# Neighbourhood attention, differential attention and an expert-choice mixture-of-experts feed-forward block

A Trainium2 kernel in raw Bass, and a series of changes to it. Each change is traced through the code, then its result is given.

The kernel normalises 1280 token rows, then runs four jobs of neighbourhood attention and four of differential attention, and ends with an output projection, a router and a loop over 16 experts. The tensor engine multiplies many operands split into a rounded high part and a low remainder, and puts products and transposes into PSUM tensors `S`, `PT`, `O` and `G`; the scalar engine makes the high parts and exponentials, the vector engine the low parts and biases. Units alternate between `O` and `G` by parity, with `out_ready` and `out_copied` each started at 2 so that two units are in flight. The pool normalises heads, stores them to `y_d`, gathers expert tokens by `idx_n` and scatters results into `acc_d` by `idx_c`. All order between engines comes from hand-written semaphore counts, and the `Own` class keeps the pool's own count over loops.

## The inputs

The reference program's inputs, by name, type and shape:

~~~text
x_prompt: float32 [1, 1024, 1024]
x_sample: float32 [1, 256, 1024]
mix_norm_w: float32 [1, 1024]
w_in: float32 [1, 1024, 3072]
na_rpb: float32 [1, 8, 15, 31]
na_norm_w: float32 [1, 64]
t5_table: float32 [32, 4]
lambda_q1: float32 [1, 64]
lambda_k1: float32 [1, 64]
lambda_q2: float32 [1, 64]
lambda_k2: float32 [1, 64]
subln_w: float32 [1, 128]
w_out: float32 [1, 1024, 1024]
ffn_norm_w: float32 [1, 1024]
w_router: float32 [1, 1024, 16]
w_gate: float32 [1, 16, 1024, 2816]
w_up: float32 [1, 16, 1024, 2816]
w_down: float32 [1, 16, 2816, 1024]
final_norm_w: float32 [1024]
~~~

## The kernel

This version passes the check below. Parts that the changes do not touch are left out, as marked.

~~~python
import math
import numpy as np
import concourse.bass as bass
from concourse import mybir
from concourse.alu_op_type import AluOpType as ALU
F32 = mybir.dt.float32
F32R = mybir.dt.float32r
BF16 = mybir.dt.bfloat16
U32 = mybir.dt.uint32
ACT = mybir.ActivationFunctionType
AX_X = mybir.AxisListType.X
P = 128
D = 1024
KT = D // P
NPR, NSA = 1024, 256
T = NPR + NSA
TT = T // P
TPR = NPR // P
GW = 64
NA_H, NA_D, NA_KH, NA_KW = 8, 64, 8, 16
NDR, NDC = 2 * NA_KH - 1, 2 * NA_KW - 1
DF_H, DF_V = 4, 128
JOBS = 4
NE, FF = 16, 2816
FT = FF // P
CP, CS = 2 * NPR // NE, 2 * NSA // NE
CT = CP + CS
EPS = 1e-6
SCALE = 0.125
LAMBDA_INIT = 0.8 - 0.6 * math.exp(0.0)
MASKED = -1e30
BIG = 3e38
UNITS = 2 * TT
PROJ = 4
STEP = UNITS + PROJ
def na_window(t):
    if t >= TPR:
        return TPR, NSA, 7 - 2 * (t - TPR), False
    if t < 2:
        return 0, 512, 7 - 2 * t, False
    if t < 6:
        return t - 2, 576, 3, True
    return 4, 512, 3 - 2 * (t - 6), False
def na_blocks(t):
    return -(-na_window(t)[1] // P)
def na_fills(u):
    return sum(-(-na_blocks(v // 2) // 4) for v in range(u))
def df_keys(t):
    return (0, NPR) if t < TPR else (NPR, NSA)
def df_fills(t):
    return sum(2 if s < TPR else 1 for s in range(t))
NA_F, DF_F = na_fills(UNITS), df_fills(TT)
U_V0 = 0
U_QK0 = U_V0 + 2 * TT
U_NA = U_QK0 + PROJ
U_V1 = U_NA + JOBS * STEP
U_DF = U_V1 + 2 * TT
U_WO = U_DF + (JOBS - 1) * STEP + UNITS
F_X = 0
F_NA = F_X + 2 * TT
F_DF = F_NA + JOBS * NA_F
F_WO = F_DF + JOBS * DF_F
O_DF = JOBS * UNITS
W_PIECES = ([[(1024, 256)], [(1280, 256)]]
# ... lines 65 to 68 left out
NW = len(W_PIECES)
W_QKN, W_VB, W_QKD = 3, 7, 9
W_SLOT = [0, 1, 0, 0, 0, 0, 0, 1, 0, 1, 1, 1, 0, 1, 0, 1]
W_LOADS = [W_SLOT[:w + 1].count(W_SLOT[w]) for w in range(len(W_SLOT))]
GU = FT
NPC = GU + KT
PW = FT * P
NST = 6
NCV = 3
def t5_runs():
    rel = np.arange(-(NPR - 1), NPR)
    n = np.abs(rel)
    large = 8 + (np.log(np.maximum(n, 1).astype(np.float32) / np.float32(8))
                 / np.float32(math.log(16)) * np.float32(8)).astype(np.int32)
    b = np.where(rel > 0, 16, 0) + np.where(n < 8, n, np.minimum(large, 15))
    cuts = [0] + [i for i in range(1, len(b)) if b[i] != b[i - 1]] + [len(b)]
    return [(a, z, int(b[a])) for a, z in zip(cuts, cuts[1:])]
class Own:
    def __init__(self, eng, sem):
        self.eng, self.sem, self.n, self.base = eng, sem, 0, 0
    def __call__(self, ins):
        ins.then_inc(self.sem, 1)
        self.n += 1
    def wait(self):
        self.eng.wait_ge(self.sem, self.base + self.n)
    def loop(self, i, per):
        self.start, self.per, self.base, self.n = self.n, per, i * per, self.n
    def end(self, turns):
        assert self.n - self.start == self.per, (self.n - self.start, self.per)
        self.n, self.base = self.start + turns * self.per, 0
def build(nc, x_prompt, x_sample, mix_norm_w, w_in, na_rpb, na_norm_w, t5_table, lambda_q1,
# ... lines 100 to 105 left out
    G_d = nc.dram_tensor("bias_rows", (GW, NA_H * NDR, P + GW), F32).ap()
    F_d = nc.dram_tensor("t5_rows", (DF_H, 2 * NPR), F32).ap()
    Fs_d = nc.dram_tensor("t5_shifted", (DF_H, P, 2 * NPR + P), F32).ap()
    y_d = nc.dram_tensor("mixed", (T, D), F32).ap()
    hn_d = nc.dram_tensor("ffn_in", (T, D), F32).ap()
    acc_d = nc.dram_tensor("residual", (T, D), F32).ap()
    def x_rows(t):
        return xp[t * P:(t + 1) * P, :] if t < TPR else xs[(t - TPR) * P:(t - TPR + 1) * P, :]
    def out_rows(t):
        return yp[t * P:(t + 1) * P, :] if t < TPR else ys[(t - TPR) * P:(t - TPR + 1) * P, :]
    def row_of_all(ap1d, n):
        return bass.AP(ap1d.tensor, ap1d.offset, [[0, P], [1, n]])
    K = 1024
    BASE = (nc.sbuf_base + 63) // 64 * 64
    top = [0]
    def at(name, shape, dt, off):
        size = int(np.prod(shape[1:])) * (2 if dt == BF16 else 4)
        top[0] = max(top[0], off + size)
        return nc.alloc_sbuf_tensor_at(name, list(shape), dt, offset=BASE + off)
    def after(name, shape, dt):
        off, size = place[0], int(np.prod(shape[1:])) * 4
        place[0] += -(-size // 32) * 32
        return at(name, shape, dt, off)
# ... lines 129 to 132 left out
    V = at("V", [P, TT, 512], F32, 100 * K)
# ... lines 134 to 136 left out
    TE = at("TE", [P, 2, 16, GW], F32, 152 * K)
    TI = at("TI", [P, 2, 9 * GW], F32, 160 * K)
    BT = at("BT", [P, 1920], F32, 152 * K)
    E = at("E", [P, 4, 1024], F32, 165 * K)
# ... lines 141 to 197 left out
    NG = after("NG", [P, TT, NE + 1, 2], F32)
# ... lines 199 to 213 left out
    X = at("X", [P, KT, 2 * CT], F32R, 85 * K)
# ... lines 215 to 231 left out
    S = nc.alloc_psum_tensor("S", [P, 2, 1024], F32)
    PT = nc.alloc_psum_tensor("PT", [P, 2, 512], F32)
    O = nc.alloc_psum_tensor("O", [P, 512], F32)
    G = nc.alloc_psum_tensor("G", [P, 512], F32)
# ... lines 236 to 238 left out
    def sem(name):
        return nc.alloc_semaphore(name)
# ... lines 241 to 291 left out
    def piece_src(e, k):
        if k < GU:
            w = (wg, wu)[k % 2]
            c = (k // 2) * 256
            return w[bass.ds(e, 1), :, c:c + 256].rearrange("a (k p) f -> p (a k) f", p=P)
        c = (k - GU) * P
        return wd[bass.ds(e, 1), :, c:c + P].rearrange("a (f p) n -> p (a f) n", p=P)
    def piece_dst(k):
        if k < GU:
            return stg[:, k % NST, 0:2048].rearrange("p (k f) -> p k f", f=256)
        return stg[:, k % NST, :].rearrange("p (f n) -> p f n", n=P)
    with nc.Block() as block:
        @block.sync
        def _(sp):
# ... lines 306 to 309 left out
            for n, v in enumerate((lambda_q1, lambda_k1, lambda_q2, lambda_k2)):
                sp.dma_start(lam_v[:, n, :], row_of_all(v[0], NA_D)).then_inc(const_dma, 16)
            sp.dma_start(naw[:, :], row_of_all(na_norm_w[0], NA_D)).then_inc(const_dma, 16)
            sp.dma_start(slw[:, :], row_of_all(subln_w[0], DF_V)).then_inc(const_dma, 16)
            def w_slot_free(w):
                if W_LOADS[w] > 1:
                    last = max(v for v in range(w) if W_SLOT[v] == W_SLOT[w])
                    sp.wait_ge(w_split, last + 1)
# ... lines 318 to 326 left out
            def wo_piece(m):
                w = NW + m
                w_slot_free(w)
                sp.dma_start(w_st[:, W_SLOT[w], :].rearrange("p (k f) -> p k f", k=2),
                             wout[2 * m * P:(2 * m + 2) * P, :].rearrange("(k p) f -> p k f", p=P)
                             ).then_inc(w_in_st[W_SLOT[w]], 32)
# ... lines 333 to 340 left out
            def na_table(j):
                for hh_ in range(2):
                    for up in range(2):
                        q = (2 * j + hh_) * NDR
                        src = G_d[:, q:q + NDR, GW - 1:2 * GW - 1]
                        sp.dma_start(TE[GW * up:GW * up + GW, hh_, up:up + NDR, :], src).then_inc(table_in, 16)
            def df_table(h):
                sp.dma_start(BT[:, :], Fs_d[h, :, P - 1:P - 1 + 1920]).then_inc(table_in, 16)
# ... lines 349 to 365 left out
            for m in range(4):
                wo_piece(m)
            sp.wait_ge(y_stored, 16 * 2 * JOBS)
            sp.dma_start(fwb[:, :], row_of_all(ffn_norm_w[0], D)).then_inc(wrt_in, 16)
            with nc.allow_non_contiguous_dma(reason="rows of 16 of the router"):
# ... lines 371 to 386 left out
            sp.dma_start(fnb[:, :], row_of_all(final_norm_w, D)).then_inc(fnb_in, 16)
            sp.wait_ge(scattered, 16 * NE)
            sp.wait_ge(scattered_s, 16 * NE)
            for t in range(TT):
                sp.dma_start(fin[:, t, :], acc_d[t * P:(t + 1) * P, :]).then_inc(fin_in[t], 16)
# ... lines 392 to 398 left out
        def _(pe):
            pe.sem_inc(out_ready, 2)
            pe.sem_inc(pieces_done, NCV)
            def turn(f, blocks, src):
                reg, num = f
                for n in range(0, len(blocks), 4):
# ... lines 405 to 409 left out
                    for m, b in enumerate(blocks[n:n + 4]):
                        mm = pe.transpose(PT[:, bank, m * P:(m + 1) * P], src(b), identf[:, :])
                    mm.then_inc(turned, 1)
            def three(out, lhs_h, lhs_l, rhs_h, rhs_l, first, last):
                pe.matmul(out, lhs_h, rhs_h, start=first, stop=False)
                pe.matmul(out, lhs_h, rhs_l, start=False, stop=False)
                return pe.matmul(out, lhs_l, rhs_h, start=False, stop=last)
            def v_project(w, unit0):
                pe.wait_ge(w_split, w + 1)
                for t in range(TT):
# ... lines 420 to 422 left out
                    if n >= 2:
                        pe.wait_ge(scores_read, n - 1)
                    tok = slice(t * P, (t + 1) * P)
                    for k in range(KT):
                        mm = three(S[:, n % 2, 0:256], hT_h[:, k, tok], hT_l[:, k, tok],
                                   w_h[:, k, :], w_l[:, k, :], k == 0, k == KT - 1)
                    mm.then_inc(scores_ready, 1)
            def project(n, r):
                pe.wait_ge(scores_read, n + (r - 1))
                i, t0 = r // 2, (0, NPR)[r % 2]
                for c, ln in ([(0, 512), (512, 512)] if r % 2 == 0 else [(0, NSA)]):
                    for k in range(KT):
                        mm = three(S[:, r % 2, c:c + ln],
                                   w_h[:, k, i * P:(i + 1) * P], w_l[:, k, i * P:(i + 1) * P],
                                   hT_h[:, k, t0 + c:t0 + c + ln], hT_l[:, k, t0 + c:t0 + c + ln],
                                   k == 0, k == KT - 1)
                mm.then_inc(scores_ready, 1)
            def scores(n, u, t, hf, k0, chunks):
                pe.wait_ge(scores_read, n - 1)
                rows = slice(64 * hf, 64 * hf + 64)
                q = slice(t * P, (t + 1) * P)
                for at_, key, ln in chunks:
                    kk = slice(k0 + key, k0 + key + ln)
                    mm = three(S[:, u % 2, at_:at_ + ln], qk_h[rows, 0, q], qk_l[rows, 0, q],
                               qk_h[rows, 1, kk], qk_l[rows, 1, kk], True, True)
                mm.then_inc(scores_ready, 1)
            def values(o, par, fills_done, blocks, lhs, rhs, cols):
                pe.wait_ge(turned_copied, fills_done)
                pe.wait_ge(out_copied, o + 1)
                for m, b in enumerate(blocks):
                    mm = pe.matmul((O, G)[par][:, 0:cols], lhs(b), rhs(b),
                                   start=(m == 0), stop=(m == len(blocks) - 1))
                mm.then_inc(out_ready, 1)
            pe.wait_ge(ident_ready, 1)
            for t in range(TT):
                pe.wait_ge(normed, t + 1)
                turn((None, F_X + 2 * t), list(range(KT)), lambda b: E[:, t % 2, b * P:(b + 1) * P])
            v_project(0, U_V0)
            v_project(1, U_V0 + TT)
            pe.wait_ge(w_split, 3)
            for r in range(PROJ):
                project(U_QK0, r)
            with pe.Fori(0, JOBS) as i:
                n0, f0 = i * STEP + U_NA, i * NA_F
                for s in range(STEP):
                    if s < UNITS:
                        kt0, nk, _, inner = na_window(s // 2)
                        chunks = [(0, 0, 288), (512, 288, 288)] if inner else [(0, 0, nk)]
                        scores(n0 + s, s, s // 2, s % 2, kt0 * P, chunks)
# ... lines 472 to 491 left out
            def df_scores(n0, t, c):
                k0, nk = df_keys(t)
                scores(n0 + (2 * t + c), c, t, c, k0, [(a, a, min(512, nk - a)) for a in range(0, nk, 512)])
            def df_turn(i, t):
                pe.wait_ge(mixed, i * TT + (t + 1))
                turn((i * DF_F, F_DF + df_fills(t)), list(range(df_keys(t)[1] // P)),
                     lambda b: E[:, 2 * (t % 2), b * P:(b + 1) * P])
            def df_values(i, t):
                k0, nk = df_keys(t)
                values(i * TT + (O_DF + t), t % 2, i * DF_F + (F_DF + df_fills(t + 1)), list(range(nk // P)),
                       lambda b: PTs[:, t % 2, b, :], lambda b: Vj[:, k0 // P + b, :], P)
            def df_body(i, last):
# ... lines 504 to 527 left out
            def y_turn(t):
                pe.wait_ge(y_in[t % 2], 32 * (t // 2 + 1))
                turn((None, wo_fill["y", t]), list(range(KT)), lambda b: yt[:, t % 2, b * P:(b + 1) * P])
            def wo_half(t, c):
# ... lines 532 to 538 left out
                if c == 1:
                    mm.then_inc(scores_ready, 1)
            def router(t):
                pe.wait_ge(turned_copied, wo_fill["h", t] + 2)
# ... lines 543 to 546 left out
                for k in range(KT):
                    mm = pe.matmul(G[:, 0:NE], h2T[:, k, :], wrt[:, k, :],
                                   start=(k == 0), stop=(k == KT - 1))
                mm.then_inc(logits_ready, 1)
            def aff_turn(t):
                pe.wait_ge(aff_ready, t + 1)
                if t >= 1:
                    pe.wait_ge(affT_ready, t)
                pe.transpose(O[0:NE, 0:P], aff[:, t, :], identf[:, :]).then_inc(selT_ps, 1)
# ... lines 556 to 573 left out
            for t in range(TPR):
                mm = pe.transpose(S[:, 0, t * 48:(t + 1) * 48], sel[:, t * P:(t + 1) * P], identf[0:48, 0:48])
            mm.then_inc(selT_ps, 1)
            pe.wait_ge(selT_ready, 1)
            pe.matmul(S[:, 1, 0:TT * NE], tri[:, :], selT[:, :, :].rearrange("p t e -> p (t e)"),
# ... lines 579 to 581 left out
            def index_list(n):
                pe.wait_ge(onehot_ready, n)
                for t in range(TPR):
                    pe.matmul(O[:, 0:2], oh[:, t, :], NGe[:, t, :], start=(t == 0), stop=(t == TPR - 1))
                for t in range(2):
                    mm = pe.matmul(O[0:CS, 8:10], ohs[:, t, :], NGe[:, TPR + t, :], start=(t == 0), stop=(t == 1))
                mm.then_inc(idx_ps, 1)
            def x_turn(q):
                for m in range(2):
                    d = 2 * q + m
                    pe.transpose(PT[:, q % 2, m * CT:m * CT + CP], xe[:, d * P:(d + 1) * P], identf[:, :])
                    mm = pe.transpose(PT[:, q % 2, m * CT + CP:(m + 1) * CT], xes[:, d * P:(d + 1) * P],
                                      identf[0:CS, 0:CS])
                mm.then_inc(xturned, 1)
            index_list(1)
            pe.wait_ge(gathered, 16)
# ... lines 598 to 603 left out
            def two(out, hi_w, lo_w, xh, xb, first, last):
                if last:
                    pe.matmul(out[:, 0:CT], lo_w, xb, start=False, stop=False, skip_group_check=True)
                    return pe.matmul(out, hi_w, xh, start=False, stop=True, skip_group_check=True)
                pe.matmul(out, hi_w, xh, start=first, stop=False, skip_group_check=True)
                return pe.matmul(out[:, 0:CT], lo_w, xb, start=False, stop=False, skip_group_check=True)
            with pe.Fori(0, NE) as e:
                pe.wait_ge(x_split, e * 4 + 4)
                pe.wait_ge(x_b, e * 4 + 4)
                for k in range(GU):
# ... lines 614 to 618 left out
                    for m in range(2):
                        f = slice(m * P, (m + 1) * P)
                        for kt in range(KT):
                            mm = two((Pg, Pu)[k % 2][m], whk[:, kt, f], wlk[:, kt, f], X[:, kt, :], Xb[:, kt, :],
                                     kt == 0, kt == KT - 1)
                    mm.then_inc(pieces_done, 1)
                    if k == 8:
                        index_list(e + 2)
# ... lines 627 to 631 left out
                for d in range(KT):
# ... lines 633 to 641 left out
                    for f in range(FT):
                        if d == 0 and f == FT - 2:
                            pe.wait_ge(hidden_ready, e * FT + FT)
                            pe.wait_ge(hidden_b, e * FT + FT)
                        mm = two(Pd[d % 2], whk[:, f, :], wlk[:, f, :], hx[:, f, :], hb[:, f, :],
                                 f == 0, f == FT - 1)
                    mm.then_inc(pieces_done, 1)
                    if d == 0:
                        for q in (2, 3):
                            pe.wait_ge(x_split, e * 4 + (4 + q - 1))
                            x_turn(q)
                    for q in ([d // 2 - 1] if d in (2, 4, 6) else [3] if d == 7 else []):
# ... lines 654 to 658 left out
                        for m in range(2):
                            src = yTe[:, (2 * q + m) % 4, :]
                            pe.transpose(PT[:, q % 2, m * P:(m + 1) * P], src[:, 0:CP], identf[:, :])
                            mm = pe.transpose(PT[0:CS, q % 2, 256 + m * P:256 + (m + 1) * P], src[:, CP:CT],
                                              identf[:, :])
                        mm.then_inc(yturned, 1)
        @block.scalar
        def _(act):
            act.sem_inc(out_copied, 2)
            act.sem_inc(y_copied, 4)
            def w_round(w, i=None, slot=None):
                slot = W_SLOT[w]
                act.wait_ge(w_in_st[slot], 32 * W_LOADS[w] if i is None else i * 32 + 32 * W_LOADS[w])
                if w < NW:
                    dst, k = w_h[:, :, :], KT
                else:
                    dst, k = wo_h[:, 2 * (w - NW):2 * (w - NW) + 2, :], 2
                act.activation(dst, w_st[:, slot, :].rearrange("p (k f) -> p k f", k=k),
                               ACT.Copy).then_inc(w_rounded, 1)
            def h_round(t):
                for c in range(2):
                    f = F_X + 2 * t + c
                    act.wait_ge(turned, f + 1)
                    act.activation(hT_h[:, 4 * c:4 * c + 4, t * P:(t + 1) * P],
                                   PT[:, f % 2, :].rearrange("p (k n) -> p k n", k=4),
                                   ACT.Copy).then_inc(turned_hi, 1)
            w_round(0)
            for t in range(TT):
                act.wait_ge(x_in[t % 2], 16 * (t // 2 + 1))
                if t >= 1:
                    act.wait_ge(squared, t)
                act.activation(E[:, 2, :], E[:, t % 2, :], ACT.Square, accum_out=ssx[:, t:t + 1]).then_inc(squared, 1)
                if t >= 1:
                    h_round(t - 1)
# ... lines 693 to 699 left out
            def proj_round(n, r):
                i, t0, ln = r // 2, (0, NPR)[r % 2], (NPR, NSA)[r % 2]
                act.wait_ge(scores_ready, n + (r + 1))
                act.activation(qk_h[:, i, t0:t0 + ln], S[:, r % 2, 0:ln], ACT.Copy,
                               scale=(SCALE if i == 0 else 1.0)).then_inc(proj_hi, 1)
            for r in range(PROJ):
                proj_round(U_QK0, r)
            def turned_copy(reg, num, o, slot, nb):
                act.wait_ge(out_ready, o + 1)
                for n in range(0, nb, 4):
                    m = min(4, nb - n)
                    act.wait_ge(turned, reg + (num + n // 4 + 1))
                    act.activation(PTs[:, slot, n:n + m, :],
                                   PT[:, (num + n // 4) % 2, 0:m * P].rearrange("p (k n) -> p k n", n=P),
                                   ACT.Copy).then_inc(turned_copied, 1)
            def out_copy(o, par, dst, cols, ss):
                act.wait_ge(out_ready, o + 3)
                act.wait_ge(out_copied, o + 1)
                act.activation(junk[:, par, 0:cols], (O, G)[par][:, 0:cols], ACT.Square, accum_out=ss)
                act.activation(dst, (O, G)[par][:, 0:cols], ACT.Copy).then_inc(out_copied, 1)
            def exps(n, slot, nk, col, t, c):
                act.wait_ge(scores_read, n + 1)
                act.activation(E[:, slot, 0:nk], E[:, slot, 0:nk], ACT.Exp, scale=-1.0,
                               bias=nmax[:, col:col + 1], accum_out=lsum[:, t, c:c + 1]).then_inc(exp_done, 1)
            with act.Fori(0, JOBS) as i:
                n0, f0 = i * STEP + U_NA, i * NA_F
                act.wait_ge(heads_normed, i + 1)
                for s in range(STEP):
                    if 2 <= s < UNITS + 2:
                        u = s - 2
                        turned_copy(f0, F_NA + na_fills(u), i * UNITS + u, u % 2, na_blocks(u // 2))
                    if 4 <= s < UNITS + 4:
                        u = s - 4
                        out_copy(i * UNITS + u, u % 2, o_all[:, u // 2, 64 * (u % 2):64 * (u % 2) + 64], 64,
                                 sso[:, u // 2, u % 2:u % 2 + 1])
                    if s < UNITS:
                        exps(n0 + s, s % 4, na_window(s // 2)[1], s, s // 2, s % 2)
                    else:
# ... lines 738 to 744 left out
            def df_body(i, last):
                n0 = i * STEP + U_DF
                def tcopy(t):
                    turned_copy(i * DF_F, F_DF + df_fills(t), i * TT + (O_DF + t), t % 2, df_keys(t)[1] // P)
                def ocopy(t):
                    out_copy(i * TT + (O_DF + t), t % 2, o_all[:, t, :], DF_V, sso[:, t, 0:1])
                act.wait_ge(heads_normed, i + (JOBS + 1))
                for t in range(TT):
# ... lines 753 to 780 left out
            def y_round(t):
                for c in range(2):
                    f = wo_fill["y", t] + c
                    act.wait_ge(turned, f + 1)
                    act.activation(yT_h[:, t % 2, 4 * c:4 * c + 4, :],
                                   PT[:, f % 2, :].rearrange("p (k n) -> p k n", k=4),
                                   ACT.Copy).then_inc(turned_hi, 1)
            y_round(0)
            for t in range(TT + 1):
                if t >= 1:
                    act.wait_ge(x2_ready, t)
                    if t >= 2:
                        act.wait_ge(ss2_ready, t - 1)
                    act.activation(sq2[:, :], x2t[:, :], ACT.Square,
                                   accum_out=ssx[:, TT + t - 1:TT + t]).then_inc(ss2_ready, 1)
                if t + 1 < TT:
                    y_round(t + 1)
                if t >= 1:
                    act.wait_ge(logits_neg, t)
                    u = t - 1
                    act.activation(eg[:, u % 2, :], lg[:, u % 2, :], ACT.Exp, scale=-1.0,
                                   bias=nmax[:, u:u + 1], accum_out=lsum[:, u, 0:1]).then_inc(logits_exp, 1)
            def index_copy(n):
                act.wait_ge(idx_ps, n)
                act.activation(idx_n[:, 0:1], O[:, 0:1], ACT.Copy)
                act.activation(gate_n[:, 0:1], O[:, 1:2], ACT.Copy)
                act.activation(idx_n[0:CS, 1:2], O[0:CS, 8:9], ACT.Copy)
                act.activation(gate_n[0:CS, 1:2], O[0:CS, 9:10], ACT.Copy).then_inc(idx_ready, 1)
            def x_round(n, q):
                act.wait_ge(xturned, n)
                act.activation(X[:, 2 * q:2 * q + 2, 0:CT],
                               PT[:, q % 2, 0:2 * CT].rearrange("p (k n) -> p k n", k=2),
                               ACT.Copy).then_inc(x_hi, 1)
            def p_round(e, k, n):
                kk, w = k % NPC, 2048 if k % NPC < GU else PW
                loads = 16 * (NPC // NST * (k // NPC) + kk // NST + 1)
                act.wait_ge(stage_in[kk % NST], loads if e is None else e * (16 * (NPC // NST)) + loads)
                act.wait_ge(pieces_done, n + 1)
                act.activation(wh[:, kk % NCV, 0:w], stg[:, kk % NST, 0:w], ACT.Copy).then_inc(rounded, 1)
            act.wait_ge(scores_ready, U_WO + TT)
            p_round(None, 0, 0)
# ... lines 822 to 825 left out
            with act.Fori(0, NE) as e:
                for k in range(NPC + 1):
# ... lines 828 to 830 left out
                    if 0 <= j < GU:
                        bank, lo = ((Pg, glo), (Pu, ulo))[j % 2]
                        for m in range(2):
                            act.activation(lo[:, m, :], bank[m][:, CT:2 * CT], ACT.Copy).then_inc(lows_copied, 1)
                    elif j >= GU:
                        d = j - GU
                        act.activation(ylo[:, d % 2, :], Pd[d % 2][:, CT:2 * CT], ACT.Copy).then_inc(lows_copied, 1)
                    early = k == GU
                    if k < NPC and not early:
                        p_round(e, k + 2, e * NPC + (k + 2))
                    if 0 <= j < GU:
                        for m in range(2):
# ... lines 843 to 846 left out
                            else:
                                act.wait_ge(hidden_made, e * FT + (f + 1))
                                act.activation(hx[:, f, 0:CT], hh[:, m, :], ACT.Copy).then_inc(hidden_hi, 1)
                    if early:
                        p_round(e, k + 2, e * NPC + (k + 2))
# ... lines 852 to 863 left out
            for t in range(TT):
                act.wait_ge(fin_in[t], 16)
                if t >= 1:
                    act.wait_ge(fin_sq, t)
                act.activation(sq3[:, :], fin[:, t, :], ACT.Square, accum_out=ssx[:, t:t + 1]).then_inc(fin_sq, 1)
        @block.vector
        def _(dve):
# ... lines 871 to 891 left out
            def h_lows(t):
                for c in range(2):
                    f = F_X + 2 * t + c
                    dve.wait_ge(turned_hi, f + 1)
                    out = (slice(None), slice(4 * c, 4 * c + 4), slice(t * P, (t + 1) * P))
                    dve.tensor_tensor(hT_l[out], PT[:, f % 2, :].rearrange("p (k n) -> p k n", k=4),
                                      hT_h[out].bitcast(F32), ALU.subtract).then_inc(turned_copied, 1)
            dve.wait_ge(const_ready, 1)
            A, C = msk_w[:, 0, :], msk_w[:, 1, :]
# ... lines 901 to 916 left out
            for t in range(TT):
                dve.wait_ge(rstd_ready, t + 1)
                dve.scalar_tensor_tensor(E[:, t % 2, :], E[:, t % 2, :], rsx[:, t:t + 1], E[:, 3, :],
                                         ALU.mult, ALU.mult).then_inc(normed, 1)
                if t >= 1:
                    h_lows(t - 1)
            h_lows(TT - 1)
            dve.wait_ge(F_out, 16)
            def v_copy(unit0, half_):
                for t in range(TT):
                    n = unit0 + t
                    dve.wait_ge(scores_ready, n + 1)
                    dve.tensor_copy(V[:, t, 256 * half_:256 * half_ + 256], S[:, n % 2, 0:256]).then_inc(scores_read, 1)
# ... lines 930 to 937 left out
            def proj_lows(n, n_hi, r):
                i, t0, ln = r // 2, (0, NPR)[r % 2], (NPR, NSA)[r % 2]
                dve.wait_ge(proj_hi, n_hi + (r + 1))
                dve.scalar_tensor_tensor(qk_l[:, i, t0:t0 + ln], S[:, r % 2, 0:ln], SCALE if i == 0 else 1.0,
                                         qk_h[:, i, t0:t0 + ln].bitcast(F32), ALU.mult,
                                         ALU.subtract).then_inc(scores_read, 1)
            for r in range(PROJ):
                proj_lows(U_QK0, 0, r)
            def bias_max(n, slot, src, bias, dst, col):
                dve.wait_ge(scores_ready, n + 1)
                dve.sem_inc(dve_waits, 1)
                dve.tensor_tensor_reduce(dst, src, bias, -1.0, BIG, ALU.add, ALU.min,
                                         nmax[:, col:col + 1]).then_inc(scores_read, 1)
            with dve.Fori(0, JOBS) as i:
                n0 = i * STEP + U_NA
                dve.wait_ge(table_ready, i + 1)
                for s in range(UNITS):
# ... lines 955 to 969 left out
                    if s == 1:
                        dve.wait_ge(out_ready, i * UNITS + 2)
                        dve.wait_ge(scores_read, U_V0 + 2 * TT)
                        dve.tensor_copy(Vj[:, :, :], V[:, :, bass.ds(i * P, P)]).then_inc(vj_ready, 1)
                    if s == 8:
                        w_lows(W_QKN, i)
# ... lines 976 to 993 left out
            def df_body(i, last):
                n0 = i * STEP + U_DF
                dve.wait_ge(table_in, i * 16 + (16 * 4 * JOBS + 16))
                for t in range(TT):
# ... lines 998 to 1010 left out
                    if t == 0:
                        dve.wait_ge(out_ready, i * TT + (O_DF + 2))
                        dve.wait_ge(scores_read, U_V1 + 2 * TT)
                        if isinstance(i, int):
# ... lines 1015 to 1031 left out
            def y_lows(t):
                for c in range(2):
                    f = wo_fill["y", t] + c
                    dve.wait_ge(turned_hi, F_NA + 2 * t + c + 1)
                    out = (slice(None), t % 2, slice(4 * c, 4 * c + 4), slice(None))
                    dve.tensor_tensor(yT_l[out], PT[:, f % 2, :].rearrange("p (k n) -> p k n", k=4),
                                      yT_h[out].bitcast(F32), ALU.subtract).then_inc(turned_copied, 1)
            def affT_copy(t):
                dve.wait_ge(selT_ps, t + 1)
                r0, c0 = (0, t) if t < TPR else (32, t - TPR)
                dve.tensor_copy(affT[r0:r0 + NE, c0 * P:(c0 + 1) * P],
                                O[0:NE, 0:P]).then_inc(affT_ready, 1)
# ... lines 1044 to 1127 left out
            def p_lows(k, n):
                kk, w = k % NPC, 2048 if k % NPC < GU else PW
                dve.wait_ge(rounded, n + 1)
                dve.tensor_tensor(wl[:, kk % NCV, 0:w], stg[:, kk % NST, 0:w], wh[:, kk % NCV, 0:w].bitcast(F32),
                                  ALU.subtract).then_inc(split, 1)
            def x_lows(n, q):
                dve.wait_ge(x_hi, n)
                dve.tensor_tensor(X[:, 2 * q:2 * q + 2, CT:2 * CT],
                                  PT[:, q % 2, 0:2 * CT].rearrange("p (k n) -> p k n", k=2),
                                  X[:, 2 * q:2 * q + 2, 0:CT].bitcast(F32), ALU.subtract).then_inc(x_split, 1)
# ... lines 1138 to 1189 left out
        def _(pool):
            own = Own(pool, pool_own)
            def stand():
                pool.sem_inc(pool_waits, 1)
            pool.sem_inc(heads_normed, 1)
# ... lines 1195 to 1208 left out
            def rstd(col, n, dst_sem):
                c = slice(col, col + 1)
                own(pool.tensor_scalar(rsx[:, c], ssx[:, c], 1.0 / n, EPS, ALU.mult, ALU.add))
                own.wait()
                pool.tensor_tensor(rsx[:, c], rsx[:, c], half[:, 0:1], ALU.pow).then_inc(dst_sem, 1)
            pool.wait_ge(rows_ready, 1)
            pool.dma_start(F_d, t5_p[:, :]).then_inc(F_out, 16)
            pool.dma_start(bass.AP(G_d.tensor, G_d.offset,
                                   [[P + GW, NA_H * NDR], [NA_H * NDR * (P + GW) + 1, GW], [1, P]]),
                           rpb_p[0:NA_H * NDR, :].unsqueeze(1).to_broadcast([NA_H * NDR, GW, P])
# ... lines 1219 to 1222 left out
            pool.wait_ge(F_out, 16)
            pool.dma_start(bass.AP(Fs_d.tensor, Fs_d.offset,
                                   [[2 * NPR + P + 1, P], [P * (2 * NPR + P), DF_H], [1, 2 * NPR]]),
                           F_d.unsqueeze(0).to_broadcast([P, DF_H, 2 * NPR])).then_inc(Fs_out, 16)
            pool.wait_ge(const_dma, 16 * 7)
            own(pool.memset(TE[:, :, :, :], 0.0))
            own(pool.tensor_scalar(slw[:, :], slw[:, :], 1.0 - LAMBDA_INIT, None, ALU.mult))
            own.wait()
            pool.sem_inc(te_clear, 1)
            def bias_tables(i):
                pool.wait_ge(table_in, i * 64 + 64)
                pool.wait_ge(mask_ready, 1)
                te = TE[:, :, :, :].rearrange("p h r c -> p (h r) c")
                own(pool.tensor_tensor(te, te, mask[:, :].unsqueeze(1).to_broadcast([P, 32, GW]), ALU.add))
                own.wait()
                stand()
                for h in range(2):
                    own(pool.tensor_copy(TI[:, h, :], TE[:, h, 3:12, :].rearrange("p r c -> p (r c)")))
                own.wait()
                stand()
                own(pool.memset(TI[0:GW, :, 8 * GW:9 * GW], MASKED))
                own(pool.memset(TI[GW:P, :, 0:GW], MASKED))
                own.wait()
                pool.sem_inc(table_ready, 1)
            def heads(o_done, wide, yi):
                n = 2 * TT if wide == NA_D else TT
                if wide == NA_D:
                    ls, so = lsum[:, :, :].rearrange("p t c -> p (t c)"), sso[:, :, :].rearrange("p t c -> p (t c)")
                else:
                    ls, so = lsum[:, :, 0], sso[:, :, 0]
                a, b = ca[:, 0:n], cb[:, 0:n]
                o = o_all[:, :, :].rearrange("p t (h d) -> p (t h) d", d=wide)
                y = y_all[:, :, :].rearrange("p t (h d) -> p (t h) d", d=wide)
                pool.wait_ge(out_copied, o_done)
                own(pool.tensor_tensor(a, ls, half[:, 2 * TT:2 * TT + n], ALU.pow))
                own.wait()
                own(pool.tensor_tensor(b, so, a, ALU.mult))
                own.wait()
                own(pool.tensor_tensor(b, b, a, ALU.mult))
                own.wait()
                stand()
                own(pool.tensor_scalar(b, b, 1.0 / wide, EPS, ALU.mult, ALU.add))
                own.wait()
                own(pool.tensor_tensor(b, b, half[:, 0:n], ALU.pow))
                own.wait()
                own(pool.tensor_tensor(a, a, b, ALU.mult))
                own.wait()
                pool.wait_ge(y_stored, yi)
                pool.tensor_tensor(y, o, a.unsqueeze(2).to_broadcast([P, n, wide]), ALU.mult).then_inc(heads_normed, 1)
            def heads_scale(normed, wide, w, cols):
                n = 2 * TT if wide == NA_D else TT
                y = y_all[:, :, :].rearrange("p t (h d) -> p (t h) d", d=wide)
                pool.wait_ge(heads_normed, normed)
                own(pool.tensor_tensor(y, y, w[:, :].unsqueeze(1).to_broadcast([P, n, wide]), ALU.mult))
                own.wait()
                pool.dma_start(y_d[:, cols].rearrange("(t p) c -> p t c", p=P), y_all[:, :, :]).then_inc(y_stored, 16)
            bias_tables(0)
            with pool.Fori(0, JOBS - 1) as i:
                own.loop(i, 5 + 6 + 1)
                bias_tables(i + 1)
                heads(i * UNITS + (UNITS + 2), NA_D, i * 16)
                heads_scale(i + 2, NA_D, naw, bass.ds(i * P, P))
            own.end(JOBS - 1)
            j = JOBS - 1
            heads(j * UNITS + (UNITS + 2), NA_D, j * 16)
            heads_scale(j + 2, NA_D, naw, slice(j * P, (j + 1) * P))
            with pool.Fori(0, JOBS) as i:
                own.loop(i, 6 + 1)
                heads(i * TT + (O_DF + TT + 2), DF_V, i * 16 + 16 * JOBS)
                heads_scale(i + (JOBS + 2), DF_V, slw, bass.ds(i * P + 512, P))
            own.end(JOBS)
            pool.wait_ge(y_stored, 16 * 2 * JOBS)
            pool.wait_ge(scores_read, U_WO)
            own(pool.memset(tri[:, :], 1.0))
            own(pool.memset(one[:, :], 1.0))
            own(pool.memset(posm[:, :, NE:NE + 1], 0.0))
            own(pool.iota(iotaS[:, :], [[1, P]], base=-10000, channel_multiplier=0,
                          allow_small_or_imprecise_dtypes=True))
            own(pool.iota(NG[:, :, :, 0], [[P, TT], [0, NE + 1]], base=0, channel_multiplier=1,
                          allow_small_or_imprecise_dtypes=True))
            own(pool.memset(NG[:, :, NE:NE + 1, 1], 0.0))
            own.wait()
            pool.affine_select(out=tri[:, :], in_=tri[:, :], compare_op=ALU.is_gt, fill=0.0, base=0,
                               pattern=[[1, P]], channel_multiplier=-1).then_inc(ng_ready, 1)
            for t in range(TT):
                pool.wait_ge(ss2_ready, t + 1)
                rstd(TT + t, D, rs2_ready)
                pool.wait_ge(x2_ready, t + 1)
                pool.dma_start(acc_d[t * P:(t + 1) * P, :], x2t[:, :]).then_inc(x2_stored, 16)
                pool.wait_ge(h2_ready, t + 1)
                pool.dma_start(hn_d[t * P:(t + 1) * P, :], h2t[:, :]).then_inc(h2_stored, 16)
            pool.wait_ge(h2_stored, 16 * TT)
            pool.wait_ge(x2_stored, 16 * TT)
            def gather(n):
                pool.wait_ge(idx_ready, n)
                stand()
                pool.indirect_dma_start(xe[:, :], None, hn_d,
                                        bass.IndirectOffsetOnAxis(ap=idx_n[:, 0:1], axis=0)).then_inc(gathered, 16)
                pool.indirect_dma_start(xes[:, :], None, hn_d,
                                        bass.IndirectOffsetOnAxis(ap=idx_n[0:CS, 1:2], axis=0)).then_inc(gathered_s, 16)
            def x_bf16(n, q):
                pool.wait_ge(x_hi, n)
                stand()
                pool.tensor_copy(Xb[:, 2 * q:2 * q + 2, :],
                                 X[:, 2 * q:2 * q + 2, 0:CT].bitcast(F32)).then_inc(x_b, 1)
            gather(1)
            for q in range(4):
                x_bf16(q + 1, q)
            with pool.Fori(0, NE) as e:
                own.loop(e, 4)
                pool.wait_ge(scattered, e * 16)
                pool.wait_ge(scattered_s, e * 16)
                stand()
                own(pool.tensor_copy(idx_c[:, 0:1], idx_n[:, 0:1]))
                own(pool.tensor_copy(gate_c[:, 0:1], gate_n[:, 0:1]))
                own(pool.tensor_copy(idx_c[0:CS, 1:2], idx_n[0:CS, 1:2]))
                own(pool.tensor_copy(gate_c[0:CS, 1:2], gate_n[0:CS, 1:2]))
                own.wait()
                pool.sem_inc(idx_held, 1)
                for f in range(FT):
                    pool.wait_ge(hidden_hi, e * FT + (f + 1))
                    stand()
                    pool.tensor_copy(hb[:, f, :], hx[:, f, 0:CT].bitcast(F32)).then_inc(hidden_b, 1)
                    if f == 11:
                        gather(e + 2)
                for q in range(4):
                    x_bf16(e * 4 + (4 + q + 1), q)
                pool.wait_ge(y_copied, e * 4 + 8)
                stand()
                pool.indirect_dma_start(acc_d, bass.IndirectOffsetOnAxis(ap=idx_c[:, 0:1], axis=0), ye[:, :], None,
                                        compute_op=ALU.add).then_inc(scattered, 16)
                pool.indirect_dma_start(acc_d, bass.IndirectOffsetOnAxis(ap=idx_c[0:CS, 1:2], axis=0), yes[:, :],
                                        None, compute_op=ALU.add).then_inc(scattered_s, 16)
            own.end(NE)
            for t in range(TT):
                pool.wait_ge(fin_sq, t + 1)
                rstd(t, D, fin_rstd)
_INS = ['x_prompt', 'x_sample', 'mix_norm_w', 'w_in', 'na_rpb', 'na_norm_w', 't5_table', 'lambda_q1',
        'lambda_k1', 'lambda_q2', 'lambda_k2', 'subln_w', 'w_out', 'ffn_norm_w', 'w_router', 'w_gate',
        'w_up', 'w_down', 'final_norm_w']
_OUTS = [((1, NPR, D), 'float32'), ((1, NSA, D), 'float32')]
def kernel(**inputs):
    import numpy as _np
    import concourse.bacc as _bacc
    from concourse import mybir as _mybir
    from concourse.bass_utils import run_bass_kernel_spmd as _run
    nc = _bacc.Bacc("TRN2", target_bir_lowering=False, num_devices=1)
    arrays, args = {}, []
    for name in _INS:
        a = _np.ascontiguousarray(inputs[name])
        arrays[f"in_{name}_dram"] = a
        args.append(nc.dram_tensor(f"in_{name}_dram", a.shape, _mybir.dt.from_np(a.dtype), kind="ExternalInput").ap())
    for i, (shape, dtype) in enumerate(_OUTS):
        dt = _mybir.dt.from_np(_np.dtype(dtype))
        args.append(nc.dram_tensor(f"out_{i}_dram", shape, dt, kind="ExternalOutput").ap())
# ... lines 1378 to 1382 left out
~~~

## The check

Each version is built for the chip and then run in the instruction-level simulator with its race detector on. The run must end, and the outputs must be finite and agree with the reference within bounds. A version can fail by a data race (a PSUM bank conflict among them), a semaphore race, a deadlock, NaN or inf, wrong values, a read of memory that it has not written, or a refusal by the build. The simulator fills memory that was never written with NaN and refuses most reads of bytes that still belong to an earlier tile.

## Change 1, to the kernel above

~~~diff
--- before.py
+++ after.py
@@ -1353,6 +1353,8 @@
                                         compute_op=ALU.add).then_inc(scattered, 16)
                 pool.indirect_dma_start(acc_d, bass.IndirectOffsetOnAxis(ap=idx_c[0:CS, 1:2], axis=0), yes[:, :],
                                         None, compute_op=ALU.add).then_inc(scattered_s, 16)
+                pool.wait_ge(scattered, e * 16 + 16)
+                pool.wait_ge(scattered_s, e * 16 + 16)
             own.end(NE)
             for t in range(TT):
                 pool.wait_ge(fin_sq, t + 1)
~~~

The change makes the pool wait, at the end of each expert's turn, for that turn's two scatters into acc_d. Two things are to be checked: whether scattered and scattered_s reach e * 16 + 16 from the increments issued up to that point, and whether nothing the two scatters need depends on work the pool does only in its next turn, such as idx_held or hidden_b.

Each turn issues one indirect DMA with `.then_inc(scattered, 16)` and one with `.then_inc(scattered_s, 16)`. After turn e has issued its pair, e + 1 DMAs stand behind each semaphore, worth `e * 16 + 16`. The first turn waits for 16 and the last for 256, which is `16 * NE`. The new waits follow both DMAs on the pool's queue, so every increment they need has been issued.

The scatters read `ye`, `yes` and `idx_c`. Before them the pool has passed `own.wait()` behind the `idx_c` copies and `pool.wait_ge(y_copied, e * 4 + 8)`. This turn's `idx_held` increment, its 22 copies that raise `hidden_b` and its four `x_bf16` calls also come earlier in the program. `pe.wait_ge(hidden_b, e * FT + FT)` asks for nothing past those 22 copies.

The next turn opened with `pool.wait_ge(scattered, e * 16)`, whose e is one larger: the same number. No pool work lies between the two waits. After the last turn, the sync engine loads `fin` only behind `16 * NE` as well. No circle can close.

Verdict: it passes the check.

Result: the version passed the check.

## Change 2, to the kernel above

~~~diff
--- before.py
+++ after.py
@@ -715,8 +715,8 @@
             def out_copy(o, par, dst, cols, ss):
                 act.wait_ge(out_ready, o + 3)
                 act.wait_ge(out_copied, o + 1)
-                act.activation(junk[:, par, 0:cols], (O, G)[par][:, 0:cols], ACT.Square, accum_out=ss)
-                act.activation(dst, (O, G)[par][:, 0:cols], ACT.Copy).then_inc(out_copied, 1)
+                act.activation(junk[:, par, 0:cols], O[:, par * P:par * P + cols], ACT.Square, accum_out=ss)
+                act.activation(dst, O[:, par * P:par * P + cols], ACT.Copy).then_inc(out_copied, 1)
             def exps(n, slot, nk, col, t, c):
                 act.wait_ge(scores_read, n + 1)
                 act.activation(E[:, slot, 0:nk], E[:, slot, 0:nk], ACT.Exp, scale=-1.0,
~~~

The change makes out_copy read both parities from two column ranges of O, at par * P, where it read O for even units and G for odd ones. Two things are to be checked: whether values writes, for each par, the columns that out_copy now reads, and whether the scalar engine's reads of O never meet a matmul of the other parity in the same bank.

`values` still writes `(O, G)[par][:, 0:cols]`: par 0 into `O`, par 1 into `G`, from column 0 in both. `out_copy` now reads `O[:, par * P:par * P + cols]`. With 64 columns, par 0 reads `O` columns 0:64, which match. Par 1 reads `O` columns 128:192, while its result lies in `G`. Every printed write to `O` before the expert loop stays below column 128: `values` is at most P wide, `aff_turn` uses 0:P and `index_list` uses 0:2 and 8:10. For unit 1 the wait for `out_ready` at 4 is met by 2 plus two units, so the Square goes ahead on columns that nothing has written. A chip would read stale bytes there in place of unit 1's output.

For the bank, unit 0's read is safe: unit 1 writes `G`, and unit 2 waits for `out_copied` at 3, which unit 0's copy brings. Unit 1's read has no such guard against unit 2's matmuls into `O`, a second fault. That one needs unit 2 as the other party. The unwritten read needs only unit 1's Square, and unit 2's columns 0:64 cannot fill 128:192.

Verdict: it reads memory that it has not written, or goes out of bounds.

Result: the version read memory that it had not written, or went out of bounds.

~~~text
RuntimeError: Attempt to read data for psum tensor O (id: 3) accessed memory that's uninitialized
~~~

## Change 3, on top of change 1

~~~diff
--- before.py
+++ after.py
@@ -1244,7 +1244,7 @@
                 own(pool.memset(TI[GW:P, :, 0:GW], MASKED))
                 own.wait()
                 pool.sem_inc(table_ready, 1)
-            def heads(o_done, wide, yi):
+            def heads(o_done, wide):
                 n = 2 * TT if wide == NA_D else TT
                 if wide == NA_D:
                     ls, so = lsum[:, :, :].rearrange("p t c -> p (t c)"), sso[:, :, :].rearrange("p t c -> p (t c)")
@@ -1267,29 +1267,29 @@
                 own.wait()
                 own(pool.tensor_tensor(a, a, b, ALU.mult))
                 own.wait()
-                pool.wait_ge(y_stored, yi)
                 pool.tensor_tensor(y, o, a.unsqueeze(2).to_broadcast([P, n, wide]), ALU.mult).then_inc(heads_normed, 1)
-            def heads_scale(normed, wide, w, cols):
+            def heads_scale(normed, wide, w, cols, stored):
                 n = 2 * TT if wide == NA_D else TT
                 y = y_all[:, :, :].rearrange("p t (h d) -> p (t h) d", d=wide)
                 pool.wait_ge(heads_normed, normed)
                 own(pool.tensor_tensor(y, y, w[:, :].unsqueeze(1).to_broadcast([P, n, wide]), ALU.mult))
                 own.wait()
                 pool.dma_start(y_d[:, cols].rearrange("(t p) c -> p t c", p=P), y_all[:, :, :]).then_inc(y_stored, 16)
+                pool.wait_ge(y_stored, stored)
             bias_tables(0)
             with pool.Fori(0, JOBS - 1) as i:
                 own.loop(i, 5 + 6 + 1)
                 bias_tables(i + 1)
-                heads(i * UNITS + (UNITS + 2), NA_D, i * 16)
-                heads_scale(i + 2, NA_D, naw, bass.ds(i * P, P))
+                heads(i * UNITS + (UNITS + 2), NA_D)
+                heads_scale(i + 2, NA_D, naw, bass.ds(i * P, P), i * 16 + 16)
             own.end(JOBS - 1)
             j = JOBS - 1
-            heads(j * UNITS + (UNITS + 2), NA_D, j * 16)
-            heads_scale(j + 2, NA_D, naw, slice(j * P, (j + 1) * P))
+            heads(j * UNITS + (UNITS + 2), NA_D)
+            heads_scale(j + 2, NA_D, naw, slice(j * P, (j + 1) * P), 16 * JOBS)
             with pool.Fori(0, JOBS) as i:
                 own.loop(i, 6 + 1)
-                heads(i * TT + (O_DF + TT + 2), DF_V, i * 16 + 16 * JOBS)
-                heads_scale(i + (JOBS + 2), DF_V, slw, bass.ds(i * P + 512, P))
+                heads(i * TT + (O_DF + TT + 2), DF_V)
+                heads_scale(i + (JOBS + 2), DF_V, slw, bass.ds(i * P + 512, P), i * 16 + 16 * (JOBS + 1))
             own.end(JOBS)
             pool.wait_ge(y_stored, 16 * 2 * JOBS)
             pool.wait_ge(scores_read, U_WO)
@@ -1330,9 +1330,6 @@
                 x_bf16(q + 1, q)
             with pool.Fori(0, NE) as e:
                 own.loop(e, 4)
-                pool.wait_ge(scattered, e * 16)
-                pool.wait_ge(scattered_s, e * 16)
-                stand()
                 own(pool.tensor_copy(idx_c[:, 0:1], idx_n[:, 0:1]))
                 own(pool.tensor_copy(gate_c[:, 0:1], gate_n[:, 0:1]))
                 own(pool.tensor_copy(idx_c[0:CS, 1:2], idx_n[0:CS, 1:2]))
~~~

The change moves the y_stored wait from heads to just after the store in heads_scale, and drops the scattered and scattered_s waits and the stand() opening each expert's turn. Two things are to be checked: whether the stored counts at all three call sites match the stores issued so far, and whether the waits closing a turn keep idx_c and gate_c from being overwritten while the previous turn still uses them.

`heads_scale` issues one store per call, with `.then_inc(y_stored, 16)`, and then waits for `stored`. The first loop runs three turns with `i * 16 + 16`: 16, 32, 48. The single call is the fourth store and waits for `16 * JOBS`, 64. The last loop waits for `i * 16 + 16 * (JOBS + 1)`: 80, 96, 112, 128, for stores five to eight. Each count equals the stores issued so far. The next write of `y_all`, the final `tensor_tensor` in `heads`, lies behind the previous store's wait, and the first call has no store before it.

The scatters read `idx_c[:, 0:1]` and `idx_c[0:CS, 1:2]`. In the version it starts from, turn e - 1 closes with `scattered` and `scattered_s` at `e * 16`, after both scatters. Turn e's copies into `idx_c` and `gate_c` come later on the same queue, so they stand behind exactly the counts that the dropped opening waits asked for. Turn 0 has no earlier scatter. The dropped `stand()` only raised `pool_waits`, which no printed wait names, and four `own(...)` calls remain for `own.loop(e, 4)`.

Verdict: it passes the check.

Result: the version passed the check.
